# A change to a kernel

A Trainium2 kernel in raw Bass. Each change is traced through the code before it is run; then its result is given, and at the end why.

## The inputs

From the reference program:

~~~python
D_MODEL = 1024
BATCH = 1
SEQ = 256
DEPTH = 1
CTX_LEN = 256
GRID_W = 64
D_MIX = 1024
HEAD_DIM = 64
N_Q_HEADS = 8
N_KV_HEADS = 2
Q_PER_KV = N_Q_HEADS // N_KV_HEADS
D_ATTN = N_Q_HEADS * HEAD_DIM
D_KV = N_KV_HEADS * HEAD_DIM
N_GM_GROUPS = 8
GM_GROUP_DIM = 64
D_GM = N_GM_GROUPS * GM_GROUP_DIM
CHUNK = 128
Q_BLOCK = 128
D_IN = D_ATTN + 2 * D_KV + 2 * D_GM
ROPE_THETA = 10000.0
N_EXPERTS = 16
CAPACITY_FACTOR = 2
EXPERT_FF = 2048
EPS = 1e-6
DEPTH_2 = 2
MIX_W = 512
N_BRANCH = 4
SWA_HEADS = 8
SWA_KV_HEADS = 2
SWA_WINDOW = 128
CONV_K = 3
NSA_HEADS = 8
NSA_KV_HEADS = 2
CMP_BLOCK = 32
CMP_STRIDE = 16
CMP_HIDDEN = 256
SEL_BLOCK = 64
SEL_TOPK = 16
NSA_WINDOW = 512
RET_HEADS = 4
RET_QK_DIM = 64
RET_V_DIM = 128
RET_CHUNK = 128
ROPE_BASE = 10000.0
D_FF = 2816
SWA_Q = SWA_HEADS * HEAD_DIM
SWA_KV = SWA_KV_HEADS * HEAD_DIM
NSA_Q = NSA_HEADS * HEAD_DIM
NSA_KV = NSA_KV_HEADS * HEAD_DIM
RET_QK = RET_HEADS * RET_QK_DIM
RET_V = RET_HEADS * RET_V_DIM
def setup_inputs(seed=0):
    out = dict(first_inputs(seed))
    for name, value in second_inputs(seed + 1).items():
        if name != "x":
            out[name + "_2"] = value
    return out
def setup_inputs(seed=0):
    import zlib
    import numpy as np
    out = dict(_drawn_inputs(seed))
    spreads = {}
    factors = {'q_gain': 8.0,
     'k_gain': 8.0,
     'ffn1_norm_2': 3.608,
     'merge_gate_bias_2': 8.0,
     'swa_q_gain_2': 23.153,
     'swa_k_gain_2': 80.776,
     'swa_sinks_2': 200.0,
     'nsa_q_gain_2': 67.173,
     'nsa_k_gain_2': 65.395,
     'cmp_pos_k_2': 24.534,
     'cmp_pos_v_2': 40.875,
     'ret_norm_gain_2': 23.028,
     'ffn2_norm_2': 5.539}
    for name, (base, spread) in spreads.items():
        noise = np.random.default_rng([zlib.crc32(name.encode()), seed]).standard_normal(out[name].shape)
        drawn = base * np.exp(spread * noise) if base else spread * noise
        out[name] = __import__('jax').numpy.asarray(drawn.astype(out[name].dtype))
    for name, factor in factors.items():
        out[name] = (out[name] * factor).astype(out[name].dtype)
    return out
~~~

## The kernel

This version passes the check below. Parts that the changes do not touch are left out, as marked.

~~~python
from contextlib import ExitStack
import concourse.bass as bass
import numpy as np
from concourse import mybir
ALU = mybir.AluOpType
ACT = mybir.ActivationFunctionType
F32 = mybir.dt.float32
U32 = mybir.dt.uint32
AX_X = mybir.AxisListType.X
P = 128
D = 1024
KC = D // P
T = 256
TT = T // P
HD = 64
EPS = 1e-6
SCALE = HD ** -0.5
# ... lines 18 to 23 left out
NL = 2
# ... lines 25 to 57 left out
XB, XL = 10, 12
V2_LOADS = 21
# ... lines 60 to 63 left out
V2 = dict(ffn1=0, mix=8, ffn2=16, merge=24, conv=56, ret=68, aq=72, ak=73, cq=74, kc=75, ks=76, kw=77, pos=78)
V2_N = 110
DEBUG = ''
def const_table():
# ... lines 68 to 101 left out
    for name, a in parts:
        at[name] = (n, a.shape[1])
        n += a.shape[1]
    return np.ascontiguousarray(np.concatenate([a for _, a in parts], axis=1).astype(np.float32)), at
def build(nc, a, out, const, const_at):
    with ExitStack() as ctx:
        def sb(name, shape, dt=F32):
            return ctx.enter_context(nc.sbuf_tensor(name, shape, dt))
# ... lines 110 to 112 left out
        cst = sb("cst", [P, const.shape[1]])
        X = sb("X", [P, TT, D])
# ... lines 115 to 123 left out
        vrow = sb("vrow", [P, P])
# ... lines 125 to 143 left out
        sinks = small[:, 156:164]
# ... lines 145 to 167 left out
        v2_in = sem("v2_in")
# ... lines 169 to 181 left out
        x_updated = sem("x_updated")
# ... lines 183 to 340 left out
        HC = vrow[:, 0:120].rearrange("p (s h n) -> p s h n", s=2, h=2)
# ... lines 342 to 346 left out
        class Steps:
# ... lines 348 to 354 left out
            def loop(self, var, times, per):
                self.outer = (self.n, times, per)
                self.base = self.base + var * per
            def end(self):
                n, times, per = self.outer
                assert self.n - n == per, f"{self.sem}: {self.n - n} steps a turn, not {per}"
                self.base, self.n = 0, n + times * per
        @block.sync
        def _(sp):
            def load(n, dst, src, turns=0):
                if n >= RING or not isinstance(turns, int):
                    sp.wait_ge(unit_done, turns * RING + (n - RING + 1))
                sp.dma_start(dst, src).then_inc(landed[n % RING], 16)
# ... lines 368 to 385 left out
            if DEBUG:
                sp.wait_ge(x_updated, 4)
                sp.dma_start(DEBUG[1][:, 0:16], PBf[:, 0:16]).then_inc(out_sent, 16)
                sp.wait_ge(out_sent, 16)
                sp.wait_ge(x_updated, 4)
                sp.dma_start(DEBUG[2][:, 0:4096], QT[:, 0:4096]).then_inc(out_sent, 16)
                sp.dma_start(DEBUG[3], YT[:].rearrange("p a b c -> p (a b c)")).then_inc(out_sent, 16)
                sp.dma_start(DEBUG[4][:, 272:296], small[:, 272:296]).then_inc(out_sent, 16)
                sp.dma_start(DEBUG[5], X[:].rearrange("p t n -> p (t n)")).then_inc(out_sent, 16)
                sp.wait_ge(out_sent, 80)
# ... lines 396 to 398 left out
            with sp.Fori(0, NE) as e:
                for u in range(16):
                    ch, w, half = u // 4, (w1, w3)[u // 2 % 2], u % 2
                    load(U_EXPERT + u, slot(u).rearrange("p (k n) -> p k n", k=4),
                         w[bass.ds(e * D + 512 * half, 512), 512 * ch:512 * ch + 512].rearrange("(k p) n -> p k n", p=P),
                         e * 2)
                for u in range(8):
                    load(U_EXPERT + 16 + u, slot(16 + u).rearrange("p (k n) -> p k n", k=2),
                         w2[bass.ds(e * EFF + 256 * u, 256), :].rearrange("(k p) n -> p k n", p=P), e * 2)
            if DEBUG:
                sp.wait_ge(x_updated, XB)
                for t in range(TT):
                    sp.dma_start(DEBUG[0][P * t:P * t + P, :], X[:, t, :]).then_inc(out_sent, 16)
                sp.wait_ge(out_sent, 112)
# ... lines 413 to 418 left out
            with sp.Fori(0, NL) as l:
                turns = l * LAYER_TURNS
                def cols(n, w, c0, c1=None):
                    c1 = c0 + 256 if c1 is None else c1
                    load(U_LAYER + n, slot(n)[:, 0:KC * (c1 - c0)].rearrange("p (k n) -> p k n", k=KC),
                         w[bass.ds(l * D, D), c0:c1].rearrange("(k p) n -> p k n", p=P), turns)
                def ffn(first, i):
                    def step(u, turn, done):
                        n = U_LAYER + first + 3 * u
                        for j, w in enumerate((gates[i], ups[i])):
                            load(n + j, slot(n + j).rearrange("p (k n) -> p k n", k=KC),
                                 w[bass.ds(l * D, D), bass.ds(done + 256 * u, 256)].rearrange("(k p) n -> p k n", p=P), turn)
                        load(n + 2, slot(n + 2).rearrange("p (k n) -> p k n", k=2),
                             downs[i][bass.ds(l * FF + done + 256 * u, 256), :].rearrange("(k p) n -> p k n", p=P), turn)
                    with sp.Fori(0, 2) as b:
# ... lines 434 to 438 left out
                if DEBUG:
                    sp.wait_ge(x_updated, l * XL + (XB + 4))
                    for t in range(TT):
                        sp.dma_start(DEBUG[0][bass.ds(l * 512 + 256 + P * t, P), :], X[:, t, :]).then_inc(out_sent, 16)
                    sp.wait_ge(out_sent, l * 64 + 144)
                for i, c0 in enumerate([0, 256, 512, C_CQ, C_CQ + 256, C_KS, C_KS + 256, C_DQ, C_DQ + 256, C_DV, C_DV + 256]):
                    cols(L_TOK + i, w_in2, c0)
                cols(L_TOK + 11, w_in2, C_G, C_G + 24)
                for i, c0 in enumerate([C_BX + 256 * j for j in range(6)] + [C_KC, C_DG, C_DG + 256]):
                    cols(L_FEAT + i, w_in2, c0)
                for i in range(4):
                    n = U_LAYER + L_CMP + i
                    sp.wait_ge(unit_done, turns * RING + (n - RING + 1))
                    for half, name in enumerate(("cmp_wk1_2", "cmp_wv1_2")):
                        w = a[name].rearrange("l r h -> (l r) h")
                        sp.dma_start(slot(n)[64 * half:64 * half + 64, :].rearrange("p (k n) -> p k n", k=8),
                                     w[bass.ds(l * 2048 + 512 * i, 512), :].rearrange("(k p) n -> p k n", p=64)
                                     ).then_inc((cmp_landed, landed[n % RING])[half], 16)
                n = U_LAYER + L_CMP + 4
                sp.wait_ge(unit_done, turns * RING + (n - RING + 1))
                for half, name in enumerate(("cmp_wk2_2", "cmp_wv2_2")):
                    w = a[name].rearrange("l r h -> (l r) h")
                    sp.dma_start(slot(n)[:, 128 * half:128 * half + 128].rearrange("p (k n) -> p k n", k=2),
                                 w[bass.ds(l * 256, 256), :].rearrange("(k p) n -> p k n", p=P)
                                 ).then_inc((cmp_landed, landed[n % RING])[half], 16)
                for i, b in enumerate(BRANCHES):
                    g = L_GATE + 6 * i
                    for j in range(3):
                        cols(g + j, w_in2, C_GATES + 1024 * b + 256 * j)
                    for j in range(2):
                        load(U_LAYER + g + 3 + j, slot(g + 3 + j).rearrange("p (k n) -> p k n", k=2),
                             w_br[bass.ds(l * 2048 + 512 * b + 256 * j, 256), :].rearrange("(k p) n -> p k n", p=P), turns)
                    cols(g + 5, w_in2, C_GATES + 1024 * b + 768)
                for j in range(4):
                    load(U_LAYER + L_OUT + j, slot(L_OUT + j).rearrange("p (k n) -> p k n", k=2),
                         w_out2[bass.ds(l * D + 256 * j, 256), :].rearrange("(k p) n -> p k n", p=P), turns)
                if DEBUG:
                    sp.wait_ge(x_updated, l * XL + (XB + 8))
                    for t in range(TT):
                        sp.dma_start(DEBUG[0][bass.ds(l * 512 + 512 + P * t, P), :], X[:, t, :]).then_inc(out_sent, 16)
                    sp.wait_ge(out_sent, l * 64 + 176)
                ffn(L_FFN2, 1)
            sp.wait_ge(x_updated, XB + XL * NL)
            for t in range(TT):
                sp.dma_start(out[0, P * t:P * t + P, :], X[:, t, :]).then_inc(out_sent, 16)
            sp.wait_ge(out_sent, 16 * TT + (240 if DEBUG else 0))
        @block.tensor
        def _(pe):
            mm, tr = nc.tensor.matmul, nc.tensor.transpose
            pe.wait_ge(const_in, 16)
            pe.wait_ge(vrow_in, 16 * 6)
            tr(ps[:, 0, 0:V1_N], vrow[0:V1_N, :], ident[0:V1_N, 0:V1_N]).then_inc(cols_turned, 1)
            pe.wait_ge(mod_lhs, 2)
            with pe.Fori(0, 2) as i:
                def mod_part(m):
                    bank = 4 + m % 2
                    if m >= 2:
                        pe.wait_ge(part_copied, i * 6 + (m - 1))
                    elif m < 2:
                        pe.wait_ge(part_copied, i * 6)
                    for k in range(KC):
                        if k % 4 == 0:
                            wait_unit(pe, U_MOD + 2 * m + k // 4, i)
                        j = k % 4
                        last = mm(ps[32 * j:32 * j + 32, bank, :], modL[:, k, :],
                                  slot(2 * m + k // 4)[:, 512 * j:512 * j + 512], start=(k < 4), stop=(k >= 4))
                        if j == 3:
                            last.then_inc(unit_done, 1)
                def mod_sum(m):
                    pe.wait_ge(part_copied, i * 6 + (m + 1))
                    if m < 4:
                        if m == 0:
# ... lines 511 to 546 left out
            for m, u in enumerate((0, 1, 2, 2, 3, 4, 5, 6)):
# ... lines 548 to 570 left out
            def attention(units, base, scores):
# ... lines 572 to 582 left out
                def weigh(i, unit):
# ... lines 584 to 587 left out
                    for h in range(heads):
                        for k in range(keys):
                            b = h * keys + k
                            last = mm(ps[:, 6 + i % 2, HD * h:HD * h + HD], PT[:, i % 2, P * b:P * b + P], value(k),
# ... lines 592 to 597 left out
                for i, unit in enumerate(units):
# ... lines 599 to 602 left out
            def scores1(i, unit):
                t, hp = unit[0], unit[4]
                g = hp // 2
                for h in range(2):
                    off = 64 * h
                    last = mm(ps[:, 2 * (i % 2) + h, :], qT1[off:off + 64, hp, P * t:P * t + P],
                              kT1[off:off + 64, g, :], start=True, stop=True)
                last.then_inc(scores_full, 1)
            def value1(g):
                return lambda k: (B1[:, k, FB_V + HD * g:FB_V + HD * g + HD] if k < 2
                                  else B1[:, k - 2, FB_CV + HD * g:FB_CV + HD * g + HD])
# ... lines 614 to 618 left out
            for t in range(TT):
                for g in range(8):
                    last = mm(ps[:, t, HD * g:HD * g + HD], wsT[:, g, :], B1[:, t, FB_VV + HD * g:FB_VV + HD * g + HD],
                              start=True, stop=True)
                last.then_inc(gm_full, 1)
            def turn_y(tiles, src, done, base):
                for n, j in enumerate(tiles):
# ... lines 626 to 635 left out
            def project_out(n, turns, src):
                for k in range(KC):
                    if k % 2 == 0:
                        wait_unit(pe, n + k // 2, turns)
                    for half in range(2):
                        for t in range(TT):
                            last = mm(ps[:, 4 + 2 * t + half, :], src[:, k, P * t:P * t + P],
                                      slot(n + k // 2)[:, D * (k % 2) + 512 * half:D * (k % 2) + 512 * half + 512],
# ... lines 644 to 662 left out
            with pe.Fori(0, NE) as e:
# ... lines 664 to 704 left out
                for q in range(4):
# ... lines 706 to 709 left out
                    for half in range(2):
                        for j in range(4):
                            f = 4 * q + j
                            w = slot(n + j // 2)
                            last = mm(ps[32 * j:32 * j + 32, 4 + half, :], HT[:, f, :],
                                      w[:, D * (j % 2) + 512 * half:D * (j % 2) + 512 * half + 512],
# ... lines 716 to 728 left out
            with pe.Fori(0, NL) as l:
                turns = l * LAYER_TURNS
                def ffn(f, first):
# ... lines 732 to 738 left out
                                          slot(n + w)[:, 256 * k + P * (q % 2):256 * k + P * (q % 2) + P], ZT[:, k, :],
                                          start=(k == 0), stop=(k == KC - 1))
                        last.then_inc(ffn_full, 1)
                    def down(q, done, turn):
                        n = U_LAYER + first + 3 * (q // 2)
                        pe.wait_ge(ffn_hidden, done + (q + 1))
                        if q % 2 == 0:
                            wait_unit(pe, n + 2, turn)
                        for half in range(2):
                            for t in range(TT):
                                last = mm(ps[:, 2 * t + half, :], FH[:, q % 4, P * t:P * t + P],
                                          slot(n + 2)[:, D * (q % 2) + 512 * half:D * (q % 2) + 512 * half + 512],
                                          start=(q == 0), stop=(q == FCH - 1), skip_group_check=True)
                                if half == 1 and (q % 2 == 0 or t == 1):
                                    last.then_inc(unit_done, 1)
                    done = f * FCH
                    gate_up(0, turns)
                    gate_up(1, turns)
                    down(0, done, turns)
                    with pe.Fori(0, 2) as b:
                        for q in range(1, 9):
                            gate_up(q + 1, turns + b)
                            down(q, done + b * 8, turns + b)
                    for q in range(17, FCH):
# ... lines 763 to 768 stand in the diff
                normed(l * 3 + 3)
                ffn(l * 2, L_FFN1)
                norm(l * 3 + 4)
                normed(l * 3 + 4)
                na, nv = l * TILES_A + B1_A, l * TILES_V + B1_V
                for m in range(21):
                    n = U_LAYER + L_TOK + m
                    if m >= 4:
                        wait_tile(pe, m - 4, TILE_BY, na, nv)
                    wait_unit(pe, n, turns)
                    if m < 11:
                        last = tok_tile(ZT, n, 4 + m % 4, 256)
                    elif m == 11:
                        last = tok_tile(ZT, n, 4 + m % 4, 24)
                    else:
                        for c in range(2):
                            for k in range(KC):
                                w = slot(n)[:, 256 * k:256 * k + 256]
                                if m != 18:
                                    last = mm(ps[:, 4 + m % 4, 256 * c:256 * c + 256], w[:, P * c:P * c + P], ZT[:, k, :],
                                              start=(k == 0), stop=(k == KC - 1))
                                    continue
                                for s in range(2):
                                    last = mm(ps[64 * s:64 * s + 64, 4 + m % 4, 256 * c:256 * c + 256],
                                              w[:, P * s + HD * c:P * s + HD * c + HD], ZT[:, k, :],
# ... lines 794 to 837 left out
                for hh in range(2):
                    last = mm(ps[0:30, 4, 0:HD], HC[:, 0, hh, :], slot(n)[:, HD * hh:HD * hh + HD],
                              start=(hh == 0), stop=(hh == 1))
                for g in range(2):
                    for hh in range(2):
                        last = mm(ps[0:NCMP, 5, HD * g:HD * g + HD], HC[:, 1, hh, NCMP * g:NCMP * g + NCMP],
                                  slot(n)[:, P + HD * hh:P + HD * hh + HD], start=(hh == 0), stop=(hh == 1))
# ... lines 845 to 850 left out
                for i, (tk, tq) in enumerate(((0, 0), (0, 1), (1, 1))):
                    for h in range(4):
                        off = 64 * (h % 2)
                        c = 256 * (i % 2) + P * (h // 2)
                        last = mm(ps[:, 2 * (i // 2) + h % 2, c:c + P], dT[off:off + 64, 2 + h // 2, P * tk:P * tk + P],
                                  dT[off:off + 64, h // 2, P * tq:P * tq + P], start=True, stop=True)
# ... lines 857 to 869 left out
                def scores2(qT, kind):
                    def scores(i, unit):
                        t, _, keys, _, g = unit
                        for h in range(4):
                            hq = 4 * g + h
                            off = 64 * (hq % 2)
                            c = 256 * (h // 2)
                            last = mm(ps[:, 2 * (i % 2) + h % 2, c:c + P * keys],
                                      qT[off:off + 64, hq // 2, P * t:P * t + P],
                                      kT[off:off + 64, kind, g, 0:P * keys], start=True, stop=True)
                        last.then_inc(scores_full, 1)
                    return scores
                def value2(col, g):
                    return lambda k: PB[:, k, col + HD * g:col + HD * g + HD]
# ... lines 884 to 889 left out
                for t in range(TT):
                    for h in range(8):
                        off = 64 * (h % 2)
                        c = 32 * (4 * t + h // 2)
                        last = mm(ps[:, h % 2, c:c + NCMP], cqT[off:off + 64, h // 2, P * t:P * t + P],
                                  kcT[off:off + 64, NCMP * (h // 4):NCMP * (h // 4) + NCMP], start=True, stop=True)
# ... lines 896 to 918 left out
                for i, b in enumerate(BRANCHES):
                    g0 = L_GATE + 6 * i
                    for c in range(KC):
# ... lines 922 to 929 left out
                        for k in range(4):
                            last = mm(ps[:, 4 + q % 4, 256:512],
                                      slot(br + k // 2)[:, D * (k % 2) + P * c:D * (k % 2) + P * c + P],
# ... lines 933 to 948 left out
        def _(act):
            fn = nc.scalar.activation
            for name, n in (("g_mix", 8), ("g_ffn", 8), ("b_mod", 48), ("c", 8), ("c_ctx", 8), ("b_s", 8)):
# ... lines 952 to 954 left out
                act.dma_start(vrow[V1[name]:V1[name] + n, :], src).then_inc(vrow_in, 16)
            act.dma_start(cst[:], const).then_inc(const_in, 16)
            act.dma_start(X[:], a["x"][0].rearrange("(t p) d -> p t d", p=P)).then_inc(x_in, 16)
            act.dma_start(XC, a["ctx"][0].rearrange("(t p) d -> p t d", p=P)).then_inc(ctx_in, 16)
            for i in range(2):
                c0 = (3 * i + 2) * D
                act.dma_start(GT[:, i, :], a["b_mod"][0, c0:c0 + D].partition_broadcast(P)).then_inc(rows_in, 16)
            act.dma_start(vgain, a["v_gain"][0].partition_broadcast(P)).then_inc(rows_in, 16)
            act.dma_start(qgain, a["q_gain"][0].partition_broadcast(P)).then_inc(rows_in, 16)
            act.dma_start(kgain, a["k_gain"][0].partition_broadcast(P)).then_inc(rows_in, 16)
            act.dma_start(wsR, a["w_s"][0].rearrange("g i j -> i g j")).then_inc(ws_in, 16)
            def squares(v, src):
                if not isinstance(v, int) or v:
                    act.wait_ge(norm_turned, v * 4)
                for t in range(TT):
                    fn(Z[:, t, :], src[:, t, :], ACT.Square, scale=D ** -0.5,
                       accum_out=ss[:, t:t + 1]).then_inc(norm_squares, 1)
            def norm_out(v, dst, scale, bias=None):
                for b in (0, 2):
                    act.wait_ge(norm_turned, v * 4 + (b + 1))
                    for c in (2 * b, 2 * b + 1):
                        fn(dst[:, c, :], ps[:, b, 256 * (c % 2):256 * (c % 2) + 256], ACT.Identity, scale=scale(c),
                           bias=bias(c) if bias else 0.0).then_inc(norm_out_a, 1)
            act.wait_ge(x_in, 16)
            squares(0, X)
            act.wait_ge(cols_copied, 1)
            fn(cs, vcol[:, V1["c"]:V1["c"] + 16], ACT.Silu).then_inc(c_silu, 1)
            with act.Fori(0, 2) as i:
# ... lines 983 to 988 stand in the diff
            norm_out(0, ZT, col(scaleA, 0), col(scaleB, 0))
            act.wait_ge(ctx_in, 16)
            squares(1, XC)
            norm_out(1, CT, col(scaleA, 1), col(scaleB, 1))
            def tile1(m, func):
                if m == 2:
                    act.wait_ge(kv_full, 1)
                else:
                    wait_done(act, U_WIN + (0, 1, 2, 2, 3, 4, 5, 6)[m])
                fn(B1[:, :, 256 * m:256 * m + 256], ps[:, 4 + m % 4, :].rearrange("p (t n) -> p t n", t=TT), func
                   ).then_inc(tile_out_a, 1)
            tile1(0, ACT.Copy)
            tile1(2, ACT.Copy)
            act.wait_ge(tile_out_a, 2)
            act.wait_ge(tile_out_v, 2)
            fn(SQ1, B1[:, :, 0:896], ACT.Square, scale=HD ** -0.5).then_inc(head_squares, 1)
            for m in range(4, 8):
                tile1(m, ACT.Gelu)
            act.wait_ge(tile_out_a, 6)
            act.wait_ge(head_sums, 1)
            for t in range(TT):
                fn(PART[t], B1[:, t, FB_VV:FB_VV + 512], ACT.Square, scale=512 ** -0.5,
                   accum_out=lsum[:, t:t + 1]).then_inc(vv_squares, 1)
            def turn_copy(dst, n_full, bank, **kw):
                act.wait_ge(turn_full, n_full)
                if kw:
                    fn(dst, ps[:, bank, :], ACT.Identity, **kw).then_inc(turn_out_a, 1)
# ... lines 1016 to 1048 left out
            act.wait_ge(x_updated, 4)
            act.dma_start(gfinal, a["g_final"].partition_broadcast(P)).then_inc(gfinal_in, 16)
            squares(2, X)
            norm_out(2, ZT, col(scaleA, 2), col(scaleB, 2))
            act.wait_ge(aff_max, 2)
            for t in range(TT):
                fn(AFF[:, t, :], ps[:, 4, NE * t:NE * t + NE], ACT.Exp, bias=hrs[:, t:t + 1],
                   accum_out=lsum[:, 2 + t:3 + t]).then_inc(aff_exp, 1)
            with act.Fori(0, NE) as e:
                def part_copy(ch):
                    wait_done(act, U_EXPERT + 4 * ch + 1, e * 2)
                    fn(PG[ch % 2], ps[:, 4, :], ACT.Copy).then_inc(pg_copied, 1)
                def silu(ch):
                    act.wait_ge(sums_full, e * 4 + (ch + 1))
                    act.wait_ge(ht_ready, e * 4 + ch)
                    fn(SG, ps[:, 6 + ch % 2, 0:P], ACT.Silu).then_inc(sg_ready, 1)
                for ch in range(4):
                    part_copy(ch)
                    if ch:
                        silu(ch - 1)
                silu(3)
                wait_done(act, U_EXPERT + 23, e * 2)
                fn(YE[:, 0:512], ps[:, 4, :], ACT.Copy).then_inc(ye_a, 1)
            act.wait_ge(x_updated, 8)
            for t in range(TT):
                fn(ZP[:, 2048 + D * t:2048 + D * t + D], X[:, t, :], ACT.Square, scale=D ** -0.5,
                   accum_out=ss[:, t:t + 1]
                   ).then_inc(final_squares, 1)
# ... lines 1077 to 1109 stand in the diff
                    def silu(q, done):
                        act.wait_ge(ffn_full, done + (q + 1))
                        fn(FS[:, q % 4, :], ps[:, 4 + q % 4, 0:256], ACT.Silu).then_inc(ffn_silu, 1)
                    done = f * FCH
                    with act.Fori(0, FCH // 4) as b:
                        for q in range(4):
# ... lines 1116 to 1121 stand in the diff
                ffn(l * 2)
                act.wait_ge(x_updated, l * XL + (XB + 4))
                squares(l * 3 + 4, X)
                norm_out(l * 3 + 4, ZT, vc("mix"))
                def tile(m, dst, func=ACT.Copy, n=256, parts=TT):
                    wait_done(act, L_TOK + m, vt)
                    fn(dst, ps[:, 4 + m % 4, 0:parts * n].rearrange("p (t n) -> p t n", t=parts), func
                       ).then_inc(tile_out_a, 1)
                na, nv = l * TILES_A + B1_A, l * TILES_V + B1_V
                for m in (0, 2, 4, 6):
                    tile(m, PB[:, :, 256 * m:256 * m + 256])
                act.wait_ge(tile_out_a, na + 4)
                act.wait_ge(tile_out_v, nv + 3)
                fn(SQ2, PB[:, :, 0:NORMED], ACT.Square, scale=HD ** -0.5).then_inc(head_squares, 1)
                for m in (8, 10):
                    tile(m, PB[:, :, 256 * m:256 * m + 256])
                tile(11, PB[:, :, PB_G:PB_G + 24], ACT.Sigmoid, n=24)
                act.wait_ge(head_sums, l + 2)
                tile(13, BX[:, 2:4, :])
                tile(15, YT[:, 1, 2:4, :])
                tile(18, KCV[:])
                tile(19, YT[:, 3, 0:2, :], ACT.Silu)
                tile(20, YT[:, 3, 2:4, :], ACT.Silu)
                tf = l * 9 + 6
                for n, (dst, key) in enumerate(((QT[:, 0:512], "aq"), (QT[:, 1024:1536], "cq"), (QT[:, 2048:2560], "ak"),
                                                (QT[:, 3072:3584], "kw"), (QT[:, 4096:4608], None))):
                    kw = dict(scale=vc(key)(0)) if key else {}
                    turn_copy(dst, tf + (2 * n + 1), 2 * n % 4, **kw)
# ... lines 1150 to 1157 left out
                fn(KCN[:, 0, :], ps[0:30, 4, 0:HD], ACT.Square, scale=HD ** -0.5, accum_out=kss[0:30, :]).then_inc(kc_squares, 1)
# ... lines 1159 to 1170 left out
                        last.then_inc(exp_done, 1)
                    return exps
                units = [(t, 4, t + 1) for t in range(TT) for g in range(2)]
                attention(units, ua, False, exps2(True))
                for n in range(2):
                    y_copy(YT[:, 0, 2 * n:2 * n + 2, :], n, l * 6 + (4 + n + 1))
                act.wait_ge(cmp_shifted, l + 1)
                fn(PCv[:, :, 0:NCMP], PCv[:, :, 0:NCMP], ACT.Exp).then_inc(cmp_exp, 1)
                act.wait_ge(cmp_turned, l + 1)
                fn(PTC, ps[:, 4, :], ACT.Copy).then_inc(cmp_pt, 1)
                attention(units, ua + 4, False, exps2(False))
                attention(units, ua + 8, False, exps2(False))
                act.wait_ge(att_full, ua + 12)
                act.wait_ge(ret_centred, l + 1)
                fn(PR[:, 0, :].rearrange("p (t n) -> p t n", t=TT), PB[:, :, PB_DQ:PB_DQ + 512], ACT.Square,
                   scale=P ** -0.5).then_inc(ret_squares, 1)
                for n in range(2):
                    y_copy(YT[:, 2, 2 * n:2 * n + 2, :], n, l * 6 + (6 + n + 1))
                for i, b in enumerate(BRANCHES):
                    for c in range(KC):
                        q = 8 * i + c
                        if c % 2:
                            wait_done(act, L_GATE + 6 * i + (c // 2 if c < 6 else 5), vt)
                        else:
                            act.wait_ge(gate_even, l * 16 + (q // 2 + 1))
# ... lines 1196 to 1201 stand in the diff
                ffn(l * 2 + 1)
        @block.vector
        def _(dve):
            tt, ts, stt = nc.vector.tensor_tensor, nc.vector.tensor_scalar, nc.vector.scalar_tensor_tensor
            copy, reduce = nc.vector.tensor_copy, nc.vector.tensor_reduce
            own = Steps(dve, vsteps)
            def over(ap, n):
                return ap.unsqueeze(2).broadcast_to([ap.shape[0], ap.shape[1], n])
            def over3(ap, n):
                return ap.unsqueeze(3).broadcast_to([*ap.shape, n])
            dve.wait_ge(cols_turned, 1)
            copy(vcol[:, 0:V1_N], ps[:, 0, 0:V1_N]).then_inc(cols_copied, 1)
            dve.wait_ge(c_silu, 1)
            copy(modL[:, :, 0:16], over(cs[:, 0:8], 16)).then_inc(mod_lhs, 1)
            copy(modL[:, :, 16:32], over(cs[:, 8:16], 16)).then_inc(mod_lhs, 1)
            def scaled(v, src):
                dve.wait_ge(norm_rstd, v + 1)
                for t in range(TT):
                    ts(Z[:, t, :], src[:, t, :], rstd[:, t:t + 1], None, ALU.mult).then_inc(norm_scaled, 1)
            def norm_out(v, dst, scale, bias=None):
                for b in (1, 3):
                    dve.wait_ge(norm_turned, v * 4 + (b + 1))
                    for c in (2 * b, 2 * b + 1):
                        src = ps[:, b, 256 * (c % 2):256 * (c % 2) + 256]
                        if bias:
# ... lines 1227 to 1232 left out
            with dve.Fori(0, 2) as i:
                dve.wait_ge(modcols_full, i * 4 + 4)
                tt(modcol[:, bass.ds(i * 32, 32)].rearrange("p (c w) -> p c w", w=2),
                   ps[:, 6, 0:32].rearrange("p (c w) -> p c w", w=2),
                   over(vcol[:, bass.ds(i * 24 + V1["b_mod"], 16)], 2), ALU.add).then_inc(modcols_out, 1)
                for r in range(2):
                    dve.wait_ge(modrow_full, i * 2 + (r + 1))
                    row = YF[:, bass.ds(i * D + (2048 + 512 * r), 512)]
# ... lines 1241 to 1243 left out
            for n, (i, w, g) in enumerate(((0, 0, "g_mix"), (0, 1, "g_mix"), (1, 0, "g_ffn"))):
# ... lines 1245 to 1259 left out
            reduce(hss[:, 0:28], ZP[:, 2048:2048 + TT * 896].rearrange("p (h d) -> p h d", d=HD), AX_X, ALU.add
# ... lines 1261 to 1265 left out
            qk = B1[:, :, 0:640].rearrange("p t (h d) -> p t h d", d=HD)
            ck = B1[:, :, FB_CK:FB_CK + 128].rearrange("p t (h d) -> p t h d", d=HD)
            own(tt(qk, qk, over3(hr[:, :, 0:10], HD), ALU.mult))
            own(tt(ck, ck, over3(hr[:, :, 12:14], HD), ALU.mult))
            own.settle()
            def gain(g, t, h):
                return g.unsqueeze(1).unsqueeze(1).broadcast_to([P, t, h, HD])
            own(tt(qk[:, :, 0:8], qk[:, :, 0:8], gain(qgain, TT, 8), ALU.mult))
            own(tt(qk[:, :, 8:10], qk[:, :, 8:10], gain(kgain, TT, 2), ALU.mult))
            for t in range(TT):
                own(tt(KN1[:, 2 + t], ck[:, t].unsqueeze(2).broadcast_to([P, 2, 2, HD]), gain(kgain, 2, 2), ALU.mult))
            own.settle()
            def table(name, heads):
                return C(name).rearrange("p (t d) -> p t d", t=TT).unsqueeze(2).broadcast_to([P, TT, heads, 32])
            def rotate(x, name, heads, ta, tb, write):
                for half, (fa, fb, op) in enumerate((("c", "s", ALU.subtract), ("s", "c", ALU.add))):
# ... lines 1282 to 1285 left out
            def write1(half, op):
                lo, hi = 32 * half, 32 * half + 32
                for t in range(TT):
                    own(tt(KN1[:, t, :, :, lo:hi], RT1[:, 0, t, 8:10].unsqueeze(2).broadcast_to([P, 2, 2, 32]),
                           RT1[:, 1, t, 8:10].unsqueeze(2).broadcast_to([P, 2, 2, 32]), op))
# ... lines 1291 to 1334 left out
            def scale1(i, unit):
# ... lines 1336 to 1340 left out
                tt(B1[:, t, P * hp:P * hp + P].rearrange("p (h d) -> p h d", h=2),
                   ps[:, 6 + b, 0:P].rearrange("p (h d) -> p h d", h=2), over(rden[:, b, 0:2], HD), ALU.mult
                   ).then_inc(att_scaled, 1)
            attention([(t, 2, 4, hp) for t in range(TT) for hp in range(4)], 0, True, maxima1, scale1)
            for t in range(TT):
# ... lines 1346 to 1349 left out
                own(tt(vgain.rearrange("p (g d) -> p g d", g=8), ps[:, t, :].rearrange("p (g d) -> p g d", g=8),
                       over(vcol[:, V1["b_s"]:V1["b_s"] + 8], HD), ALU.add))
                own.settle()
                tt(u, u, vgain, ALU.mult).then_inc(gm_out, 1)
            def gated_update(i, bank0):
# ... lines 1355 to 1357 left out
                for b in range(4):
                    x = X[:, b // 2, 512 * (b % 2):512 * (b % 2) + 512]
                    tt(x, x, PG[b], ALU.add).then_inc(x_updated, 1)
            wait_done(dve, U_WOUT + 3)
            gated_update(0, 4)
            dve.wait_ge(x_updated, 4)
# ... lines 1364 to 1383 left out
            for rep, src in ((REPI, IDX), (REPV, VALS)):
                copy(rep.rearrange("e (j s) -> e j s", j=4), src.unsqueeze(1).broadcast_to([NE, 4, CAP])
# ... lines 1386 to 1389 left out
            with dve.Fori(0, NE) as e:
                own.loop(e, NE, 1)
                dve.wait_ge(sel_turned, e)
                ts(SEL, C("iota"), idxcol[:, bass.ds(e, 1)], None, ALU.is_equal).then_inc(sel_ready, 1)
                dve.wait_ge(scattered, e)
                ts(SELG, C("iota"), idxcol[:, bass.ds(e, 1)], gatecol[:, bass.ds(e, 1)], ALU.is_equal, ALU.mult
# ... lines 1396 to 1421 left out
            for t in range(TT):
                stt(out=X[:, t, :], in0=X[:, t, :], scalar=rstd[:, t:t + 1], in1=gfinal, op0=ALU.mult, op1=ALU.mult
                    ).then_inc(x_updated, 1)
            with dve.Fori(0, NL) as l:
                own.loop(l, NL, OWN_V)
                turns = l * LAYER_TURNS
                vt = turns + U_LAYER // RING
                def vc(key, c=0):
                    return vcol[:, V2[key] + c:V2[key] + c + 1]
                def vcf(key):
                    return lambda c: vc(key, c)
                dve.wait_ge(cols_turned, l + 2)
                copy(vcol[:, 0:V2_N], ps[:, 7, 0:V2_N]).then_inc(cols_copied, 1)
                dve.wait_ge(v2_in, l * 16 * V2_LOADS + 16 * V2_LOADS)
                own(ts(nsinks, sinks, -1.0, None, ALU.mult))
                dve.wait_ge(cols_copied, l + 2)
                def ffn(f, last_unit, update):
# ... lines 1439 to 1448 left out
                    for t in range(TT):
                        for half in range(2):
                            x = X[:, t, 512 * half:512 * half + 512]
                            stt(out=x, in0=ps[:, 2 * t + half, :], scalar=0.5, in1=x, op0=ALU.mult, op1=ALU.add
                                ).then_inc(x_updated, 1)
                    dve.wait_ge(x_updated, update)
                scaled(l * 3 + 3, X)
                norm_out(l * 3 + 3, ZT, vcf("ffn1"))
                ffn(l * 2, L_FFN1 + 32, l * XL + (XB + 4))
                scaled(l * 3 + 4, X)
                norm_out(l * 3 + 4, ZT, vcf("mix"))
# ... lines 1460 to 1463 left out
                for m in (1, 3, 5, 7, 9):
                    copy(PB[:, :, 256 * m:256 * m + 256], bank(m)).then_inc(tile_out_v, 1)
                    if m == 7:
                        dve.wait_ge(head_squares, l + 2)
                        reduce(hss[:, 0:52], ZP[:, 0:TT * NORMED].rearrange("p (h d) -> p h d", d=HD), AX_X, ALU.add
# ... lines 1469 to 1473 left out
                for c0 in (PB_AQ, PB_CQ):
                    x = PB[:, :, c0:c0 + 512].rearrange("p t (h d) -> p t h d", d=HD)
                    own(tt(x, x, over3(hr[:, :, c0 // HD:c0 // HD + 8], HD), ALU.mult))
                for k, c0 in enumerate((PB_AK, PB_KS, PB_KW)):
                    for t in range(TT):
                        x = PB[:, t, c0:c0 + P].rearrange("p (g d) -> p g d", g=2).unsqueeze(2)
                        r = hr[:, t, c0 // HD:c0 // HD + 2].unsqueeze(2).unsqueeze(3)
                        last = tt(KN[:, t, k], x.broadcast_to([P, 2, 2, HD]), r.broadcast_to([P, 2, 2, HD]), ALU.mult)
# ... lines 1482 to 1493 left out
                rotate(PB[:, :, PB_DQ:PB_DQ + 512].rearrange("p t (h d) -> p t h d", d=HD), "rope2", 8, RTa, RTb, write2)
# ... lines 1495 to 1503 left out
                for c in range(4):
                    own(ts(BX[:, c, :], ZC[:, c, 2:258], vc("conv", 8 + c), None, ALU.mult))
                for k in (1, 0):
                    own.settle()
                    for c in range(4):
                        own(stt(out=BX[:, c, :], in0=ZC[:, c, k:k + 256], scalar=vc("conv", 4 * k + c), in1=BX[:, c, :],
# ... lines 1510 to 1515 left out
                for lh in range(2):
                    last = tt(BLK[:, 16 * lh:16 * lh + 16],
                              KCV[:, :, 16 * lh:16 * lh + 16 * NCMP].rearrange("p g (n l) -> p l g n", l=16),
                              over3(over(vcol[:, V2["pos"] + 16 * lh:V2["pos"] + 16 * lh + 16], 2), NCMP), ALU.add)
                    own(last) if lh == 0 else last.then_inc(blk_ready, 1)
                tf = l * 9 + 6
                for n, (dst, scale) in enumerate(((QT[:, 512:1024], vc("aq")), (QT[:, 1536:2048], vc("cq")),
                                                  (QT[:, 2560:3072], vc("ks")), (QT[:, 3584:4096], None))):
# ... lines 1524 to 1526 left out
                for h in range(4):
                    last = copy(VB[32 * h:32 * h + NCMP, HD * h:HD * h + HD], ps[0:NCMP, 5, HD * (h // 2):HD * (h // 2) + HD])
                    own(last) if h < 3 else last.then_inc(vb_ready, 1)
                dve.wait_ge(kc_rstd, l + 1)
                ts(KCN, ps[0:30, 4, 0:HD].unsqueeze(1).broadcast_to([30, 2, HD]), krs[0:30, :], None, ALU.mult
                   ).then_inc(kcn_ready, 1)
                dve.wait_ge(kct_full, l + 1)
                ts(kcT, ps[:, 6, 0:30], vc("kc"), None, ALU.mult).then_inc(kct_out, 1)
                for i, d in enumerate(("decay0", "decay1", "decay0")):
# ... lines 1536 to 1553 left out
                def maxima2(masks, sink):
                    def maxima(i, unit):
# ... lines 1556 to 1558 left out
                        own(stt(out=pr, in0=sc, scalar=SCALE,
                                in1=C(masks[t]).unsqueeze(1).broadcast_to([P, 4, n]), op0=ALU.mult, op1=ALU.add))
                        own.settle()
                        last = reduce(negmax[:, b, :], pr, AX_X, ALU.max, negate=True)
                        if sink:
# ... lines 1564 to 1567 left out
                            last = tt(order(msink[:, b, :]), paired(sinks[:, 4 * g:4 * g + 4]), order(negmax[:, b, :]), ALU.add)
                        last.then_inc(row_max, 1)
                    return maxima
                def scale2(base, dst, gate):
                    def scale_out(i, unit):
# ... lines 1573 to 1588 left out
                        w = over3(order(rden[:, b, :]), HD)
# ... lines 1590 to 1622 left out
                for t in range(TT):
                    tt(PB[:, t, PB_CQ:PB_CQ + 512].rearrange("p (h r d) -> p r h d", h=4, r=2),
                       ps[:, 6 + t, :].rearrange("p (r h d) -> p r h d", h=4, r=2),
                       over3(cden.rearrange("p (r t h) -> p t r h", t=TT, r=2)[:, t], HD), ALU.mult).then_inc(cmp_out, 1)
# ... lines 1627 to 1634 left out
                for n in range(2):
                    dve.wait_ge(y_full, l * 6 + (8 + n + 1))
                    for c in range(2):
                        y = YT[:, 3, 2 * n + c, :]
                        last = stt(out=y, in0=ps[:, 2 + n, 256 * c:256 * c + 256], scalar=vc("ret", 2 * n + c), in1=y,
# ... lines 1640 to 1655 left out
                for t in range(TT):
                    for half in range(2):
                        x = X[:, t, 512 * half:512 * half + 512]
                        tt(x, x, ps[:, 4 + 2 * t + half, :], ALU.add).then_inc(x_updated, 1)
                dve.wait_ge(x_updated, l * XL + (XB + 8))
                scaled(l * 3 + 5, X)
                norm_out(l * 3 + 5, ZT, vcf("ffn2"))
                ffn(l * 2 + 1, L_FFN2 + 32, l * XL + (XB + 12))
            own.end()
        @block.gpsimd
        def _(pool):
# ... lines 1667 to 1670 left out
            def root(dst, mean, done, parts=P):
                own(nc.gpsimd.tensor_tensor(dst, mean, eps[0:parts, :].broadcast_to([parts, dst.shape[1]]), ALU.add))
                own.settle()
                nc.gpsimd.tensor_tensor(dst, dst, power[0:parts, :].broadcast_to([parts, dst.shape[1]]), ALU.pow
# ... lines 1675 to 1688 left out
            with pool.Fori(0, NL) as l:
                own.loop(l, NL, 6)
# ... lines 1691 to 1702 left out
_INS = ['x', 'c', 'ctx', 'c_ctx', 'w_mod', 'b_mod', 'g_mix', 'g_ffn', 'w_in', 'q_gain', 'k_gain', 'v_gain', 'w_s', 'b_s',
        'w_out', 'w_router', 'w1', 'w3', 'w2', 'g_final', 'ffn1_norm_2', 'ffn1_w_gate_2', 'ffn1_w_up_2',
        'ffn1_w_down_2', 'mix_norm_2', 'w_in_2', 'merge_gate_bias_2', 'swa_q_gain_2', 'swa_k_gain_2', 'swa_sinks_2',
        'conv_w_2', 'nsa_q_gain_2', 'nsa_k_gain_2', 'cmp_pos_k_2', 'cmp_pos_v_2', 'cmp_wk1_2', 'cmp_wk2_2',
        'cmp_wv1_2', 'cmp_wv2_2', 'ret_norm_gain_2', 'w_branch_2', 'w_out_2', 'ffn2_norm_2', 'ffn2_w_gate_2',
        'ffn2_w_up_2', 'ffn2_w_down_2']
def kernel(**inputs):
# ... lines 1710 to 1713 left out
    for name in _INS:
        arr = np.ascontiguousarray(inputs[name])
        arrays[f"in_{name}"] = arr
        args[name] = nc.dram_tensor(f"in_{name}", arr.shape, mybir.dt.from_np(arr.dtype), kind="ExternalInput").ap()
    table, at = const_table()
    arrays["in_constants"] = table
    const = nc.dram_tensor("in_constants", table.shape, F32, kind="ExternalInput").ap()
    out = nc.dram_tensor("out_0", (1, T, D), F32, kind="ExternalOutput").ap()
# ... lines 1722 to 1724 left out
~~~

## The check

Each version is built for the chip and then run in the instruction-level simulator with its race detector on. The run must end, and the outputs must be finite and agree with the reference within bounds. A version can fail by a data race, a semaphore race, a deadlock, NaN or inf, wrong values, a read of memory that it has not written, or a refusal by the build. The simulator fills memory that was never written with NaN and refuses most reads of bytes that still belong to an earlier tile. The race detector takes semaphore waits and drains, with what follows from them, as order. Queue order serves between TensorE's matmuls and transposes, except in the row-tile case below; on another engine it does not order a compute instruction's write after an earlier compute instruction's read, whatever the distance. It also counts as data races, when nothing orders them, two engines on one PSUM bank and 32-partition quadrant, reads included; two matmuls from different row tiles of one tiling mode into one bank and quadrant; and two Pool instructions in which different Q7 cores both read or both write the same 16 partitions, the cores being counted from each operand's start partition. A wait on an engine's compute instruction covers its earlier compute instructions. Most reads of SBUF or PSUM bytes last written under another tensor's name are refused, padding included.

## Change 1, to the kernel above

~~~diff
--- before.py
+++ after.py
@@ -763,6 +763,7 @@
                         if q + 1 < FCH:
                             gate_up(q + 1, turns)
                         down(q, done, turns)
+                pe.wait_ge(x_updated, l * XL + XB)
                 pe.wait_ge(v2_in, l * 16 * V2_LOADS + 16 * V2_LOADS)
                 tr(ps[:, 7, 0:V2_N], vrow[0:V2_N, :], ident[0:V2_N, 0:V2_N]).then_inc(cols_turned, 1)
                 norm(l * 3 + 3)
@@ -983,6 +984,34 @@
                 for m in range(6):
                     wait_done(act, U_MOD + 2 * m + 1, i)
                     fn(PART[m % 2], ps[:, 4 + m % 2, :], ACT.Copy).then_inc(part_copied, 1)
+            def layer_vectors(l):
+                def vec(name, key, n, per, off=0):
+                    flat = a[name]
+                    while len(flat.shape) > 1:
+                        names = " ".join("abcd"[:len(flat.shape)])
+                        flat = flat.rearrange(f"{names} -> ({names})")
+                    act.dma_start(vrow[V2[key]:V2[key] + n, :],
+                                  flat[l * per + off:l * per + off + n * P].rearrange("(k p) -> k p", p=P)).then_inc(v2_in, 16)
+                vec("ffn1_norm_2", "ffn1", 8, D)
+                vec("mix_norm_2", "mix", 8, D)
+                vec("ffn2_norm_2", "ffn2", 8, D)
+                vec("merge_gate_bias_2", "merge", 32, 4 * D)
+                vec("conv_w_2", "conv", 12, 3 * 512)
+                vec("ret_norm_gain_2", "ret", 4, 512)
+                for key, name, off, per in (("aq", "swa_q_gain_2", 0, HD), ("ak", "swa_k_gain_2", 0, HD),
+                                            ("cq", "nsa_q_gain_2", 0, HD), ("kc", "nsa_k_gain_2", 0, 3 * HD),
+                                            ("ks", "nsa_k_gain_2", HD, 3 * HD), ("kw", "nsa_k_gain_2", 2 * HD, 3 * HD)):
+                    g = a[name]
+                    g = g.rearrange("a b -> (a b)") if len(g.shape) == 2 else g.rearrange("a b c -> (a b c)")
+                    for u in range(2):
+                        act.dma_start(vrow[V2[key]:V2[key] + 1, HD * u:HD * u + HD],
+                                      g[l * per + off:l * per + off + HD].unsqueeze(0)).then_inc(v2_in, 16)
+                for u, name in enumerate(("cmp_pos_k_2", "cmp_pos_v_2")):
+                    act.dma_start(vrow[V2["pos"]:V2["pos"] + 32, HD * u:HD * u + HD],
+                                  a[name].rearrange("l r d -> (l r) d")[l * 32:l * 32 + 32, :]).then_inc(v2_in, 16)
+                act.dma_start(sinks, a["swa_sinks_2"].rearrange("l h -> (l h)")[l * 8:l * 8 + 8].partition_broadcast(P)
+                              ).then_inc(v2_in, 16)
+            layer_vectors(0)
             def col(table, i):
                 return lambda c: table[:, i, c:c + 1]
             act.wait_ge(affine_set, 5)
@@ -1077,33 +1106,6 @@
             with act.Fori(0, NL) as l:
                 turns = l * LAYER_TURNS
                 vt = turns + U_LAYER // RING
-                act.wait_ge(x_updated, l * XL + XB)
-                def vec(name, key, n, per, off=0):
-                    flat = a[name]
-                    while len(flat.shape) > 1:
-                        names = " ".join("abcd"[:len(flat.shape)])
-                        flat = flat.rearrange(f"{names} -> ({names})")
-                    act.dma_start(vrow[V2[key]:V2[key] + n, :],
-                                  flat[bass.ds(l * per + off, n * P)].rearrange("(k p) -> k p", p=P)).then_inc(v2_in, 16)
-                vec("ffn1_norm_2", "ffn1", 8, D)
-                vec("mix_norm_2", "mix", 8, D)
-                vec("ffn2_norm_2", "ffn2", 8, D)
-                vec("merge_gate_bias_2", "merge", 32, 4 * D)
-                vec("conv_w_2", "conv", 12, 3 * 512)
-                vec("ret_norm_gain_2", "ret", 4, 512)
-                for key, name, off, per in (("aq", "swa_q_gain_2", 0, HD), ("ak", "swa_k_gain_2", 0, HD),
-                                            ("cq", "nsa_q_gain_2", 0, HD), ("kc", "nsa_k_gain_2", 0, 3 * HD),
-                                            ("ks", "nsa_k_gain_2", HD, 3 * HD), ("kw", "nsa_k_gain_2", 2 * HD, 3 * HD)):
-                    g = a[name]
-                    g = g.rearrange("a b -> (a b)") if len(g.shape) == 2 else g.rearrange("a b c -> (a b c)")
-                    for u in range(2):
-                        act.dma_start(vrow[V2[key]:V2[key] + 1, HD * u:HD * u + HD],
-                                      g[bass.ds(l * per + off, HD)].unsqueeze(0)).then_inc(v2_in, 16)
-                for u, name in enumerate(("cmp_pos_k_2", "cmp_pos_v_2")):
-                    act.dma_start(vrow[V2["pos"]:V2["pos"] + 32, HD * u:HD * u + HD],
-                                  a[name].rearrange("l r d -> (l r) d")[bass.ds(l * 32, 32), :]).then_inc(v2_in, 16)
-                act.dma_start(sinks, a["swa_sinks_2"].rearrange("l h -> (l h)")[bass.ds(l * 8, 8)].partition_broadcast(P)
-                              ).then_inc(v2_in, 16)
                 def vc(key):
                     return lambda c: vcol[:, V2[key] + c:V2[key] + c + 1]
                 def ffn(f):
@@ -1116,6 +1118,7 @@
                             silu(q, done + b * 4)
                     for q in range(FCH // 4 * 4, FCH):
                         silu(q, done)
+                act.wait_ge(x_updated, l * XL + XB)
                 squares(l * 3 + 3, X)
                 act.wait_ge(cols_copied, l + 2)
                 norm_out(l * 3 + 3, ZT, vc("ffn1"))
@@ -1196,6 +1199,7 @@
                         act.wait_ge(merged, l * 32 + (q - 1)) if q >= 2 else act.wait_ge(merged, l * 32)
                         fn(GB[:, q % 2, :], ps[:, 4 + q % 4, 0:256], ACT.Sigmoid, bias=vc("merge")(KC * b + c)
                            ).then_inc(gate_ready, 1)
+                layer_vectors(1)
                 act.wait_ge(x_updated, l * XL + (XB + 8))
                 squares(l * 3 + 5, X)
                 norm_out(l * 3 + 5, ZT, vc("ffn2"))
~~~

### Trace

1. Hunks in order.
   - PE: a wait `x_updated >= l*XL + XB` is added before the `v2_in` wait and the transpose of `vrow` into bank 7.
   - ACT prologue: `layer_vectors(l)` is defined with static slices, and `layer_vectors(0)` is issued after the modulation copies. It writes `vrow` rows and `sinks`, and increments `v2_in`.
   - ACT loop head: the wait and the 21 loads are removed.
   - ACT before `squares(l * 3 + 3, X)`: the `x_updated` wait is restored.
   - ACT after the gates: `layer_vectors(1)` is issued on each turn.

2. Load count. Six `vec` calls, 6*2 gain loads, 2 position loads and 1 sinks load make 21, which equals `V2_LOADS`. The totals of `v2_in` are 336 after the prologue, 672 after turn 0 and 1008 after turn 1. PE and DVE wait for 336 at l=0 and 672 at l=1. Both values are reached.

3. Are the slices right? `conv` has per 1536 = 12*128, `merge` has 4096 = 32*128, and `ret` has 512 = 4*128. For layer 1, `kw` starts at 192+128 = 320 and ends at 384, the end of its flat tensor. The positions use rows 32:64. Rows 0..109 of `vrow` are all written: 0-72 by `vec`, 72-77 by the gains in two halves, and 78-109 by the positions. The transpose of `vrow[0:110]` sees nothing unwritten. The parameter `l` is a Python integer and hides the loop variable only inside the function.

4. Does the early batch overwrite `vrow` while the first transpose still reads it? PE does `tr(ps[:, 0, 0:V1_N], vrow...)` with `cols_turned`. DVE waits for that and increments `cols_copied`, and ACT has `act.wait_ge(cols_copied, 1)` before the modulation loop. The read is therefore finished. The first row loads were finished too, since PE waited for `vrow_in` 96.

5. Other users of `vrow`. The printed alias is `HC = vrow[:, 0:120]`, read by PE in the layer part. Its writers are left out, but they serve the compression matmuls of a turn. In turn 0 they come behind the transpose through `cols_copied >= 2`, which DVE raises and ACT and DVE both wait for. `sinks` is `small[:, 156:164]`. The neighbouring slices of `small` are left out, so a sharing with first-part scratch cannot be shown either way.

6. Bank 7 and `vcol` at l=0. Formerly ACT's wait on `x_updated` 10 held the loads back, and through them the transpose. With the loads early, could PE write bank 7 or DVE replace `vcol` too soon? The added `pe.wait_ge(x_updated, l * XL + XB)` holds PE until 10, which comes after DVE's final `stt` writes. At l=1 it holds until 22, the last update of the second FFN in turn 0. ACT's bias reads of `vcol` in turn 0 end in `gate_ready` and its norm reads in `norm_out_a`, both ahead of that update through the data chain.

7. Can the PE wait deadlock? At l=0, value 10 needs DVE's final scaling, fed by `final_squares`, which ACT issues before its loop. At l=1, value 22 needs PE work of turn 0 only. No cycle forms.

8. `squares` at loop head reads `X`, and the restored wait stands directly before it. Z is not touched between the old and new place of that wait, because the loads do not write Z.

9. `layer_vectors(1)` in turn 0. Before it ACT has passed `gate_even` 16 and `merged` 30. PE's `gate_even` matmuls follow the `HC` matmuls, and a wait on a compute instruction covers its engine's earlier compute instructions, so the `HC` reads are over. DVE's reads of `sinks`, in `nsinks` and in `msink`, precede the `merged` increments. The new writes are ordered behind both.

10. In turn 1, do the loads race with the next `HC` writes? PE waits for `v2_in` 672 before the transpose, DVE copies behind that transpose, and `HC` is written after those. ACT gets the order through `cols_copied` 3.

11. Repeated batch in turn 1. It rewrites the same layer 1 values after `merged` 62. The previous batch was waited for at 672, so the two writes are ordered. Can increments 673..1008 meet the 672 waits? They are issued only after DVE and PE passed those waits. Likewise batch two cannot meet the 336 waits. The third batch has no waiter, but no later instruction reads `vrow` or `sinks`. The Trainium skill does not say that an unawaited load is an error.

12. Forecast: a pass. The riskiest new access is the turn-end load over `vrow`, with its `HC` readers, and the `merged` and `gate_even` waits close it. The remaining doubt is the unseen layout of `small` around `sinks`, and the last unawaited batch.

Verdict before the run: it passes the check (chance of passing: 82 in 100).

### Result

The version failed with a semaphore race.

~~~text
SemaphoreRace: The program ends on core 0 but no engine of the core is ordered after these semaphore increments. Wait for each on core 0 before the program ends (a plain Pool drain also waits for Pool's own DMAs):
  semaphore $119 v2_in: Activation (I-5248) (incremented it to 688), Activation (I-5249) (incremented it to 704), Activation (I-5250) (incremented it to 720), 17 more, and last Activation (I-5268) (incremented it to 1008)
~~~

## Trying a fix

Step 11 meets this fault in its third batch: `layer_vectors(1)` of turn 1 is Activation I-5248 to I-5268, the 21 increments of `v2_in` from 688 to 1008. A repair owes a wait for 1008; ACT, which issues them, can hold it after its loop.

~~~diff
--- before.py
+++ after.py
@@ -1205,4 +1205,5 @@
                 norm_out(l * 3 + 5, ZT, vc("ffn2"))
                 ffn(l * 2 + 1)
+            act.wait_ge(v2_in, 16 * V2_LOADS * (NL + 1))
         @block.vector
         def _(dve):
~~~

The wait asks for 16 * 21 * 3 = 1008, the exact total of the prologue and two turns, so all named increments come before ACT's end. ACT has issued every load by then and none waits on a later ACT step, so no deadlock arises. The early loads and their target bytes stay as they were. The remaining risk is a wrong value around `sinks` or `HC` that the end-of-program report hid. Chance of passing: 88 in 100.

The patched version passed the check.

The run confirms that ACT's closing wait for 1008 orders the last batch before the end, and no further race or wrong value showed; the patched version was not run on a chip. It cures the fault and keeps the early loads. It gives up only that ACT may end before the redundant batch lands, and that batch is still issued. An equal wait at the end of another engine's program would serve too.

## Why change 1 failed

The rule comes from the message: at the end of the program some engine must be ordered after every DMA's semaphore increment. Before the change the loads stood at the head of each turn, and the waits of PE and DVE for `l * 16 * V2_LOADS + 16 * V2_LOADS` covered the last of them.

The outputs do not need the third batch. Whether a chip would suffer is unclear. The Trainium skill, under "DMA: Bandwidth & Descriptors", wants a semaphore at 0 at its first DMA use, and an increment after the end could break that for a later run. These loads are issued before the whole second FFN of the last turn, so they have probably landed by then (not run).

The trace in hindsight. Step 11 went wrong. It found the place, "The third batch has no waiter", and then closed it with "The Trainium skill does not say that an unawaited load is an error", so the absence of a rule served as proof. Step 2 had already counted the total against the waits.

The printed code showed the contrast. SP closes its own output DMAs with `sp.wait_ge(out_sent, ...)`, while the change adds a batch after the last wait on `v2_in` and no wait for it.

Step 9 also claims more than the printed lines show: that DVE's reads of `sinks` precede the `merged` increments, and that PE's `HC` reads precede the `gate_even` ones, rests on increments that are not printed. The message reports no race there, and the patched version passed with the same loads. Step 3 has a slip without effect: the six `vec` calls fill rows 0 to 71, not 0 to 72, and row 72 comes from the gains. The other counts hold: `merged` 30 and 62, `gate_even` 16, `x_updated` 10 and 22.

To carry over. When a load is moved a turn ahead inside a loop, total its semaphore over prologue and all turns and compare it with the largest wait. Increments above that wait are left unordered at the program's end, unless something else orders them, as a plain Pool drain does for Pool's own DMAs. This check refuses them even if nobody reads the data.
